# GQA attention: value products grouped four query tiles at a time, with the extra probability buffers, weight-stream placement and one router bank rearranged to suit

A Trainium2 kernel in Tile, reviewed for correctness before it was run.

## The reference

~~~python
import math
import jax, jax.numpy as jnp
from jax import lax
import numpy as np
D_MODEL = 1024
BATCH = 1
SEQ = 512
DEPTH = 1
GRID_W = 64
HEAD_DIM = 64
NA_HEADS = 8
NA_KH_MAX = 8
NA_KW = 16
NA_QBLK = 16
NA_BAND = 2 * NA_KW
NA_W = NA_HEADS * HEAD_DIM
GQA_HEADS = 8
GQA_KV_HEADS = 2
GQA_QBLK = 128
ROPE_THETA = 10000.0
GQA_Q_W = GQA_HEADS * HEAD_DIM
GQA_KV_W = GQA_KV_HEADS * HEAD_DIM
MEM_TOKENS = 256
MEM_HEADS = 4
MEM_HEAD_DIM = 128
MEM_W = MEM_HEADS * MEM_HEAD_DIM
N_BRANCH = 3
BRANCH_WIDTH = 512
GATE_W = N_BRANCH * D_MODEL
IN_W = 3 * NA_W + GQA_Q_W + 2 * GQA_KV_W + MEM_W + GATE_W
N_EXPERTS = 16
EC_CAPACITY_FACTOR = 2
D_FF_EXPERT = 1024
LN_EPS = 1e-5
RMS_EPS = 1e-6
DN_ALPHA = (2 * DEPTH) ** 0.25
DN_BETA = (8 * DEPTH) ** -0.25
NEG_INF = -1e30
kernel_name = "hybrid_natten_gqa_mem_ec_moe_deepnorm"
def _split_points():
    sizes = (NA_W, NA_W, NA_W, GQA_Q_W, GQA_KV_W, GQA_KV_W, MEM_W)
    return tuple(int(v) for v in np.cumsum(sizes))
def layer_norm(x, g, b):
    xf = x.astype(jnp.float32)
    mu = jnp.mean(xf, axis=-1, keepdims=True)
    var = jnp.mean(jnp.square(xf - mu), axis=-1, keepdims=True)
    return ((xf - mu) * lax.rsqrt(var + LN_EPS) * g.astype(jnp.float32) + b.astype(jnp.float32)).astype(x.dtype)
def rms_norm(x, g):
    xf = x.astype(jnp.float32)
    ms = jnp.mean(jnp.square(xf), axis=-1, keepdims=True)
    return (xf * lax.rsqrt(ms + RMS_EPS) * g.astype(jnp.float32)).astype(x.dtype)
def axial_rope_tables(seq_len):
    t = jnp.arange(seq_len)
    row = (t // GRID_W).astype(jnp.float32)
    col = (t % GRID_W).astype(jnp.float32)
    half = HEAD_DIM // 2
    inv = ROPE_THETA ** (-jnp.arange(0, half, 2, dtype=jnp.float32) / half)
    ang = jnp.concatenate([row[:, None] * inv, col[:, None] * inv], axis=-1)
    return jnp.cos(ang), jnp.sin(ang)
def apply_rope(x, cos, sin):
    xf = x.astype(jnp.float32)
    x1, x2 = xf[..., 0::2], xf[..., 1::2]
    c, s = cos[None, :, None, :], sin[None, :, None, :]
    out = jnp.stack([x1 * c - x2 * s, x1 * s + x2 * c], axis=-1).reshape(x.shape)
    return out.astype(x.dtype)
def neighbourhood_attention(q, k, v, rpb):
    S, H, dh = q.shape
    rows = S // GRID_W
    kh = min(NA_KH_MAX, rows)
    ncb = GRID_W // NA_QBLK
    qg = q.reshape(rows, ncb, NA_QBLK, H, dh)
    kg = k.reshape(rows, GRID_W, H, dh)
    vg = v.reshape(rows, GRID_W, H, dh)
    r = jnp.arange(rows)
    row_start = jnp.clip(r - kh // 2, 0, rows - kh)
    key_rows = row_start[:, None] + jnp.arange(kh)
    cb = jnp.arange(ncb)
    band_start = jnp.clip(cb * NA_QBLK - NA_KW // 2, 0, GRID_W - NA_BAND)
    key_cols = band_start[:, None] + jnp.arange(NA_BAND)
    ri = key_rows[:, None, :, None]
    ci = key_cols[None, :, None, :]
    k_blk = kg[ri, ci]
    v_blk = vg[ri, ci]
    qcol = cb[:, None] * NA_QBLK + jnp.arange(NA_QBLK)
    col_start = jnp.clip(qcol - NA_KW // 2, 0, GRID_W - NA_KW)
    kc = key_cols[:, None, :]
    in_win = (kc >= col_start[:, :, None]) & (kc < col_start[:, :, None] + NA_KW)
    dr = key_rows - r[:, None]
    dc = jnp.clip(kc - qcol[:, :, None] + NA_KW - 1, 0, 2 * NA_KW - 2)
    bias = rpb[:, (dr + NA_KH_MAX - 1)[:, None, None, :, None], dc[None, :, :, None, :]]
    scores = jnp.einsum('rcqhd,rckwhd->hrcqkw', qg, k_blk,
                        preferred_element_type=jnp.float32) * (1.0 / math.sqrt(dh))
    scores = jnp.where(in_win[None, None, :, :, None, :], scores + bias.astype(jnp.float32), NEG_INF)
    p = jax.nn.softmax(scores, axis=(-2, -1))
    out = jnp.einsum('hrcqkw,rckwhd->rcqhd', p.astype(v.dtype), v_blk)
    return out.reshape(S, H * dh)
def gqa_attention(q, k, v, q_gain, k_gain, cos, sin):
    q = apply_rope(rms_norm(q, q_gain), cos, sin)
    k = apply_rope(rms_norm(k, k_gain), cos, sin)
    B, S, Hq, dh = q.shape
    hkv = k.shape[2]
    grp = Hq // hkv
    nblk = S // GQA_QBLK
    qb = q.reshape(B, nblk, GQA_QBLK, hkv, grp, dh).transpose(1, 0, 3, 4, 2, 5)
    scale = 1.0 / math.sqrt(dh)
    def block(qi):
        s = jnp.einsum('bkgqd,bskd->bkgqs', qi, k, preferred_element_type=jnp.float32) * scale
        p = jax.nn.softmax(s, axis=-1)
        return jnp.einsum('bkgqs,bskd->bqkgd', p.astype(v.dtype), v)
    out = lax.map(block, qb)
    return out.transpose(1, 0, 2, 3, 4, 5).reshape(B, S, Hq * dh)
def memory_attention(q, mk, mv):
    B, S, H, dm = q.shape
    s = jnp.einsum('bshd,bmhd->bhsm', q, mk, preferred_element_type=jnp.float32) * (1.0 / math.sqrt(dm))
    p = jax.nn.softmax(s, axis=-1)
    return jnp.einsum('bhsm,bmhd->bshd', p.astype(mv.dtype), mv).reshape(B, S, H * dm)
def expert_choice_ffn(x, w_router, w_gate_up, w_down):
    B, T, D = x.shape
    cap = EC_CAPACITY_FACTOR * T // N_EXPERTS
    logits = jnp.einsum('btd,de->bte', x, w_router, preferred_element_type=jnp.float32)
    aff = jax.nn.softmax(logits, axis=-1)
    gate, idx = lax.top_k(jnp.swapaxes(aff, 1, 2), cap)
    bidx = jnp.arange(B)[:, None, None]
    xs = x[bidx, idx]
    h = jnp.einsum('becd,edf->becf', xs, w_gate_up)
    hg, hu = jnp.split(h, 2, axis=-1)
    ye = jnp.einsum('becf,efd->becd', jax.nn.silu(hg) * hu, w_down)
    ye = ye * gate[..., None].astype(ye.dtype)
    return jnp.zeros_like(x).at[bidx, idx].add(ye)
def setup_inputs(seed: int = 0) -> dict:
    key = jax.random.key(seed)
    ks = jax.random.split(key, 20)
    def nrm(k, shape, scale):
        return jax.random.normal(k, shape, jnp.float32) * scale
    return {
        "x": nrm(ks[0], (BATCH, SEQ, D_MODEL), 1.0),
        "mem": nrm(ks[1], (BATCH, MEM_TOKENS, D_MODEL), 1.0),
        "w_in": nrm(ks[2], (DEPTH, D_MODEL, IN_W), D_MODEL ** -0.5),
        "b_gate": nrm(ks[3], (DEPTH, GATE_W), 0.1),
        "na_rpb": nrm(ks[4], (DEPTH, NA_HEADS, 2 * NA_KH_MAX - 1, 2 * NA_KW - 1), 0.05),
        "gqa_q_gain": 1.0 + nrm(ks[5], (DEPTH, HEAD_DIM), 0.1),
        "gqa_k_gain": 1.0 + nrm(ks[6], (DEPTH, HEAD_DIM), 0.1),
        "w_mem_kv": nrm(ks[7], (DEPTH, D_MODEL, 2 * MEM_W), D_MODEL ** -0.5),
        "w_branch": nrm(ks[8], (DEPTH, N_BRANCH, BRANCH_WIDTH, D_MODEL), BRANCH_WIDTH ** -0.5),
        "w_out": nrm(ks[9], (DEPTH, D_MODEL, D_MODEL), D_MODEL ** -0.5 * DN_BETA),
        "ln1_g": 1.0 + nrm(ks[10], (DEPTH, D_MODEL), 0.1),
        "ln1_b": nrm(ks[11], (DEPTH, D_MODEL), 0.02),
        "w_router": nrm(ks[12], (DEPTH, D_MODEL, N_EXPERTS), D_MODEL ** -0.5),
        "w_gate_up": nrm(ks[13], (DEPTH, N_EXPERTS, D_MODEL, 2 * D_FF_EXPERT), D_MODEL ** -0.5),
        "w_down": nrm(ks[14], (DEPTH, N_EXPERTS, D_FF_EXPERT, D_MODEL), D_FF_EXPERT ** -0.5 * DN_BETA),
        "ln2_g": 1.0 + nrm(ks[15], (DEPTH, D_MODEL), 0.1),
        "ln2_b": nrm(ks[16], (DEPTH, D_MODEL), 0.02),
    }
def reference(x, mem, w_in, b_gate, na_rpb, gqa_q_gain, gqa_k_gain, w_mem_kv, w_branch, w_out,
              ln1_g, ln1_b, w_router, w_gate_up, w_down, ln2_g, ln2_b):
    B, S, D = x.shape
    M = mem.shape[1]
    cos, sin = axial_rope_tables(S)
    for l in range(DEPTH):
        z = jnp.einsum('bsd,df->bsf', x, w_in[l])
        q_na, k_na, v_na, q_g, k_g, v_g, q_m, gate_logits = jnp.split(z, _split_points(), axis=-1)
        rpb = na_rpb[l]
        y_na = lax.map(lambda qkv: neighbourhood_attention(qkv[0], qkv[1], qkv[2], rpb),
                       (q_na.reshape(B, S, NA_HEADS, HEAD_DIM),
                        k_na.reshape(B, S, NA_HEADS, HEAD_DIM),
                        v_na.reshape(B, S, NA_HEADS, HEAD_DIM)))
        y_gqa = gqa_attention(q_g.reshape(B, S, GQA_HEADS, HEAD_DIM),
                              k_g.reshape(B, S, GQA_KV_HEADS, HEAD_DIM),
                              v_g.reshape(B, S, GQA_KV_HEADS, HEAD_DIM),
                              gqa_q_gain[l], gqa_k_gain[l], cos, sin)
        mkv = jnp.einsum('bmd,df->bmf', mem, w_mem_kv[l])
        mk, mv = jnp.split(mkv, 2, axis=-1)
        y_mem = memory_attention(q_m.reshape(B, S, MEM_HEADS, MEM_HEAD_DIM),
                                 mk.reshape(B, M, MEM_HEADS, MEM_HEAD_DIM),
                                 mv.reshape(B, M, MEM_HEADS, MEM_HEAD_DIM))
        branches = jnp.stack([y_na, y_gqa, y_mem], axis=2)
        proj = jnp.einsum('bsgk,gkd->bsgd', branches, w_branch[l])
        gates = jax.nn.sigmoid(gate_logits + b_gate[l]).reshape(B, S, N_BRANCH, D)
        merged = jnp.sum(gates * proj, axis=2)
        mix = jnp.einsum('bsd,de->bse', merged, w_out[l])
        x = layer_norm(DN_ALPHA * x + mix, ln1_g[l], ln1_b[l])
        ffn = expert_choice_ffn(x, w_router[l], w_gate_up[l], w_down[l])
        x = layer_norm(DN_ALPHA * x + ffn, ln2_g[l], ln2_b[l])
    return x
_drawn_inputs = setup_inputs
def setup_inputs(seed=0):
    import zlib
    import numpy as np
    out = dict(_drawn_inputs(seed))
    spreads = {}
    factors = {'b_gate': 8.0,
     'na_rpb': 26.693,
     'gqa_q_gain': 8.0,
     'gqa_k_gain': 8.0,
     'ln1_b': 2.799,
     'ln2_b': 2.869}
    for name, (base, spread) in spreads.items():
        noise = np.random.default_rng([zlib.crc32(name.encode()), seed]).standard_normal(out[name].shape)
        drawn = base * np.exp(spread * noise) if base else spread * noise
        out[name] = __import__('jax').numpy.asarray(drawn.astype(out[name].dtype))
    for name, factor in factors.items():
        out[name] = (out[name] * factor).astype(out[name].dtype)
    return out
~~~

## The kernel before

This version passed the check below.

Parts that the change does not touch are left out, as marked.

~~~python
import math
from contextlib import ExitStack
import concourse.bass as bass
import concourse.tile as tile
from concourse import mybir
from concourse.masks import make_identity
from concourse._compat import with_exitstack
F32 = mybir.dt.float32
F32R = mybir.dt.float32r
F16 = mybir.dt.float16
I32 = mybir.dt.int32
AF = mybir.ActivationFunctionType
ALU = mybir.AluOpType
AX = mybir.AxisListType
PSUM = bass.MemoryType.PSUM
P = 128
D = 1024
S = 512
KD = 8
NT = 4
NEXP = 16
CAP = 64
DN_ALPHA = 2.0 ** 0.25
LN_EPS = 1e-5
RMS_EPS = 1e-6
NEG = -1e30
RSQRT_SEED = float(0x5F3759DF)
RSQRT_SEED_NEG = float(0x5F3759DF - (1 << 30) - (1 << 22))
N_UNITS = 74
RING = ("E0", "A2", "A3", "A0", "A1", "B0", "B1", "A8", "P", "PT", "A4", "raw", "G0a", "G0b", "G1a", "N", "X", "lo", "A7", "G1b", "Ma",
        "Mb", "VS", "bf")
ONCE = ("G1a", "G1b", "lo")
LEAVE = {"VS": 9, "bf": 9, "Mb": 11}
LAST_ROWS = "Mb"
PAIRED = {"X": ("lo2", "hi3"), "N": ("hiB", "hm")}
N_EARLY = 12
HOMES = {30: "E0", 31: "A5", 32: "A6", 33: "bf", N_UNITS - 1: "A7"}
X_SCALE = 1024.0
A_SCALE = 16384.0
@with_exitstack
def layer_kernel(ctx: ExitStack, tc: tile.TileContext, xt, xn, first0, wu, bgate, rpb, gains, wrt,
                 lnp, lnt, wgu, wdn, csn, nmask, tri, iota, out, dbg=None):
    nc = tc.nc
    dbg = dbg or {}
    def dump(name, ap):
        if name in dbg:
            nc.sync.dma_start(dbg[name], ap)
    cp = ctx.enter_context(tc.tile_pool(name="cp", bufs=1))
    rp = ctx.enter_context(tc.tile_pool(name="rp", bufs=1))
    sp = ctx.enter_context(tc.tile_pool(name="sp", bufs=4))
    ps = ctx.enter_context(tc.tile_pool(name="ps", bufs=1, space=PSUM))
    ctx.enter_context(tc.manual_schedule())
    def R(tag, shape, name, dt=F32, bufs=None):
        return rp.tile(shape, dt, name=name, tag=tag, bufs=bufs)
    PS_BUFS = {"mm": 3, "S0": 1, "S1": 1, "T0": 1, "T1": 1, "Y": 1}
    class Halves:
        def __init__(self, a, b):
            self.t = (a, b)
        def __getitem__(self, ix):
            k = ix[1]
            if isinstance(k, slice):
                h = k.start // 4
                k = slice(k.start - 4 * h, k.stop - 4 * h)
            else:
                h, k = divmod(k, 4)
            return self.t[h][(ix[0], k) + tuple(ix[2:])]
    def RH(tag, name, dt=F32R):
        return Halves(*(R(tag + c, [P, 4, S], name + c, dt) for c in "ab"))
    turn = {"S": 0, "T": 0}
    def PB(tag, name, shape=(P, 512), ix=None):
        if tag in turn:
            if ix is None:
                ix = turn[tag]
                turn[tag] = 1 - ix
            tag += str(ix)
        return ps.tile(list(shape), F32, name=name, tag=tag, bufs=PS_BUFS[tag])
    def small(shape, name, dt=F32, bufs=2):
        return sp.tile(shape, dt, name=name, tag=name, bufs=bufs)
    def hi_lo(hi, lo, src):
        nc.scalar.copy(hi, src)
        nc.vector.tensor_tensor(lo, src, hi.bitcast(F32), op=ALU.subtract)
    def rsqrt(y, v, hv, a):
        rsqrt_seed(y, v, hv)
        rsqrt_steps(y, hv, a)
    def rsqrt_seed(y, v, hv):
        nc.vector.tensor_scalar(y.bitcast(I32), v.bitcast(I32), -0.5, RSQRT_SEED, op0=ALU.mult, op1=ALU.add)
        nc.vector.tensor_scalar(hv, v, -0.5, None, op0=ALU.mult)
    def rsqrt_steps(y, hv, a):
        for _ in range(3):
            nc.vector.tensor_tensor(a, y, y, op=ALU.mult)
            nc.vector.tensor_tensor(a, a, hv, op=ALU.mult)
            nc.vector.scalar_tensor_tensor(y, a, 1.5, y, op0=ALU.add, op1=ALU.mult)
    def rsqrt_col(var, scale):
        v, hv, y, a = (small([P, 1], n) for n in ("rq_v", "rq_h", "rq_y", "rq_a"))
        nc.gpsimd.tensor_scalar(v, var, scale, LN_EPS, op0=ALU.mult, op1=ALU.add)
        nc.gpsimd.tensor_scalar(hv, v, -0.5, None, op0=ALU.mult)
        nc.gpsimd.tensor_scalar(y.bitcast(I32), v.bitcast(I32), -0.5, RSQRT_SEED, op0=ALU.mult, op1=ALU.add)
        for _ in range(3):
            nc.gpsimd.tensor_scalar(a, y, hv, y, op0=ALU.mult, op1=ALU.mult)
            nc.gpsimd.tensor_scalar(y, a, 1.5, y, op0=ALU.add, op1=ALU.mult)
        return y
    twins = {}
    def twin(tag, dt=F32):
        if tag not in twins:
            twins[tag] = [R(tag, [P, 2, 1024], f"{tag}_twin", dt), 0]
# ... lines 106 to 110 left out
    class Stream:
        AHEAD_DMA = 2
# ... lines 113 to 118 left out
        def _dma(self):
            i = self.nd
            if 2 <= i < 10:
                if i % 2 == 0:
                    self.wide = R(("A7", "A8", "B0", "B1")[i // 2 - 1], [P, 2, 1024], f"raw{i}")
                t = self.wide[:, i % 2]
            else:
                t = twin("raw")
            nc.sync.dma_start(t, wu[i])
            self.raw[i] = t
# ... lines 129 to 131 left out
        def _split(self):
# ... lines 133 to 135 left out
            raw = self.raw.pop(i)
            if i in HOMES:
                both = R(HOMES[i], [P, 2, 1024], f"whl{i}", F32R)
                hi, lo = both[:, 0], both[:, 1]
            else:
# ... lines 141 to 145 left out
        def prefetch(self, n=2):
            while self.ns < min(N_UNITS, self.used + n):
                self._split()
            while self.nd < min(N_UNITS, self.ns + self.AHEAD_DMA):
                self._dma()
        def take(self, n=1):
# ... lines 152 to 156 left out
    def lo_tile(i):
        if i % 3 == 2:
            return R("lo2", [P, 1024], f"wlo{i}", F32R)
        return twin("lo", F32R)
    after = {}
    ws = Stream()
    fr = [R(t, [P, 2, 768], f"first{j}") for j, t in enumerate(("A2", "Ma"))]
    fh = [R(t, [P, 2, 768], f"firsth{j}", F32R) for j, t in enumerate(("A3", "E0"))]
    fl = [R(t, [P, 2, 768], f"firstl{j}", F32R) for j, t in enumerate(("A4", "Mb"))]
    def first_part(t, k, o, n):
# ... lines 167 to 193 left out
    ident = cp.tile([P, P], F32, name="ident")
# ... lines 195 to 202 left out
    gain_t = consts[:, 256:384].rearrange("p (a d) -> p a d", a=2)
    nc.sync.dma_start(gain_t, bass.AP(tensor=gains.tensor, offset=gains.offset, ap=[[0, P], [64, 2], [1, 64]]))
    nc.gpsimd.tensor_scalar(gain_t[:, 0], gain_t[:, 0], 0.125, None, op0=ALU.mult)
    mask_t = consts[:, 384:480].rearrange("p (a d) -> p a d", a=3)
# ... lines 207 to 210 left out
    iota_t = cp.tile([P, CAP + 48], F32, name="iota_t")[:, :CAP]
    nc.sync.dma_start(iota_t, iota)
    lnT = cp.tile([P, 5, KD], F32, name="lnT")
    nc.sync.dma_start(lnT[:, :2], lnt)
    gT = cp.tile([P, KD], F32, name="gT")
# ... lines 216 to 246 left out
    ST = {}
    def g_mem():
        ST["A5"] = R("A5", [P, 2, 1024], "mkzs")
        ST["A6"] = R("A6", [P, 2, 1024], "mvzs")
        mk = R("bf", [P, 2, 4, 256], "mkT", F32R)
        mv = ST["A6"][:, 0].rearrange("p (m f) -> p m f", m=2)
        qm = [R(t, [P, 4, S], f"qmT{t}", F32R) for t in ("A2", "Ma")]
        ST.update(mkT=mk, mv=mv, qmT=qm)
# ... lines 255 to 356 left out
    def g_gqa():
        kk = R("A7", [P, 4, S], "kk", F32R)
        b1t = R("B1", [P, 2, 1024], "vgt")
        vg = b1t[:, 0, :512].rearrange("p (m f) -> p m f", m=NT)
        ST.update(khh=kk[:, 0:2], klo=kk[:, 2:4], vg=vg, qs=(R("A4", [P, 4, S], "qs0", F32R), R("A8", [P, 4, S], "qs1", F32R)),
                  rope=(R("VS", [P, 1024], "ropesq"), b1t[:, 1]), zr=R("B0", [P, 2, 1024], "ropeout"))
        for q in range(3):
            us = ws.take(2)
            zs = ST["A5" if q % 2 else "A6"][:, 1, :512 if q == 0 else 1024].rearrange("p (m c) -> p m c", m=NT)
            for m in range(NT):
                acc = PB("mm", f"gq{q}{m}")
# ... lines 368 to 451 left out
                    q = st[:, h]
                    nc.scalar.activation(q[hb:hb + 64], src, AF.Copy, scale=0.125)
                    nc.vector.scalar_tensor_tensor(q[lb:lb + 64], src, 0.125, q[hb:hb + 64].bitcast(F32),
                                                   op0=ALU.mult, op1=ALU.subtract)
                else:
                    k = st[:, 2 + h]
                    nc.scalar.copy(k[hb:hb + 64], src)
                    nc.scalar.copy(k[lb:lb + 64], src)
                    for o in (hb, lb):
                        nc.vector.tensor_tensor(klo[o:o + 64, h], src, k[o:o + 64].bitcast(F32), op=ALU.subtract)
    def g_na_gates():
        sg = [R("A4", [P, 4, S], "sg0"), R("A7", [P, 4, S], "sg1")]
        ST["sg"] = sg
        for j in range(8):
            ev = gate_piece(0, j, sg[j // 4][:, j % 4])
            yield
            ev()
    def recip_norm(pt, sm, heads):
        rc = small([P, 2], "rc")
        nc.vector.reciprocal(rc, sm)
        for h in range(2):
            nc.vector.tensor_scalar(heads(h), heads(h), rc[:, h:h + 1], None, op0=ALU.mult)
    class MemUnit:
        GROUP = 1
        def __init__(self, hp, m):
            self.hp, self.m = hp, m
        def S(self):
            self.s = PB("S", f"ms{self.hp}{self.m}", (P, 2, 256))
            for h in range(2):
                hh = 2 * self.hp + h
                qh, ql = (t[:, hh, self.m * P:(self.m + 1) * P] for t in ST["qmT"])
                kh, kl = (ST["mkT"][:, i, hh] for i in range(2))
                nc.tensor.matmul(self.s[:, h], qh, kh, start=True, stop=False)
                nc.tensor.matmul(self.s[:, h], qh, kl, start=False, stop=False)
                nc.tensor.matmul(self.s[:, h], ql, kh, start=False, stop=True)
        def soft(self):
            self.p = twin("P")[:, :512].rearrange("p (h c) -> p h c", h=2)
            nm = small([P, 2], "nm")
            self.sm = small([P, 2], "sm")
            nc.vector.tensor_reduce(nm, self.s, axis=AX.X, op=ALU.max, negate=True)
            for h in range(2):
                nc.scalar.activation(self.p[:, h], self.s[:, h], AF.Exp, bias=nm[:, h:h + 1],
                                     accum_out=self.sm[:, h:h + 1])
        def norm(self):
            recip_norm(self.p, self.sm, lambda h: self.p[:, h])
        def T(self):
            self.t = PB("T", f"mt{self.hp}{self.m}", (P, 4, P))
            for i in range(4):
                nc.tensor.transpose(self.t[:, i], self.p[:, i // 2, (i % 2) * P:(i % 2 + 1) * P], ident)
        def tev(self):
            self.pt = twin("PT")[:, :512].rearrange("p (k c) -> p k c", k=4)
            nc.vector.tensor_copy(self.pt, self.t)
        def PV(self, _):
            self.y = PB("Y", f"my{self.hp}{self.m}", (P, 2, P))
            for h in range(2):
                hh = 2 * self.hp + h
                for kc in range(2):
                    nc.tensor.matmul(self.y[:, h], ST["mv"][:, kc, hh * P:(hh + 1) * P], self.pt[:, 2 * h + kc],
                                     start=(kc == 0), stop=(kc == 1))
        def yev(self, _):
            yh, yl = ST["y2"]
            d = (slice(None), slice(2 * self.hp, 2 * self.hp + 2), slice(self.m * P, (self.m + 1) * P))
            hi_lo(yh[d], yl[d], self.y)
    class GqaUnit:
        GROUP = 2
        def __init__(self, hp, m):
            self.hp, self.m = hp, m
        def S(self):
            self.s = []
            for h in range(2):
                g = self.hp // 2
                tok = slice(self.m * P, (self.m + 1) * P)
                q = ST["qs"][g][:, 2 * (self.hp % 2) + h, tok]
                s = PB("S", f"gs{self.hp}{self.m}{h}")
                nc.tensor.matmul(s, q, ST["khh"][:, g], start=True, stop=False)
                nc.tensor.matmul(s, q, ST["klo"][:, g], start=False, stop=True)
                self.s.append(s)
        def soft(self):
            self.p = twin("P").rearrange("p (h c) -> p h c", h=2)
            self.sm = small([P, 2], "sm")
            nm = small([P, 2], "nm")
            for h in range(2):
                nc.vector.tensor_reduce(nm[:, h:h + 1], self.s[h], axis=AX.X, op=ALU.max, negate=True)
                nc.scalar.activation(self.p[:, h], self.s[h], AF.Exp, bias=nm[:, h:h + 1],
                                     accum_out=self.sm[:, h:h + 1])
        def norm(self):
            recip_norm(self.p, self.sm, lambda h: self.p[:, h])
        def T(self):
            self.t = []
            for h in range(2):
                t = PB("T", f"gt{self.hp}{self.m}{h}", (P, 4, P))
                for kc in range(4):
                    nc.tensor.transpose(t[:, kc], self.p[:, h, kc * P:(kc + 1) * P], ident)
                self.t.append(t)
        def tev(self):
            self.pt = twin("PT").rearrange("p (h k c) -> p h k c", h=2, k=4)
            nc.vector.tensor_copy(self.pt[:, 0], self.t[0])
            nc.scalar.copy(self.pt[:, 1], self.t[1])
        def PV(self, group):
            self.y = PB("Y", f"gy{self.hp}{self.m}")
            kvh = self.hp // 2
            for j, u in enumerate(group):
                for kc in range(4):
                    for h in range(2):
                        nc.tensor.matmul(self.y[h * 64:h * 64 + 64, j * P:(j + 1) * P],
                                         ST["vg"][:, kc, kvh * 64:kvh * 64 + 64], u.pt[:, h, kc],
                                         start=(kc == 0), stop=(kc == 3))
        def yev(self, group):
            yh, yl = ST["y1"]
            n = len(group) * P
            d = (slice(None), self.hp, slice(self.m * P, self.m * P + n))
            hi_lo(yh[d], yl[d], self.y[:, :n])
    def na_bias(hp):
        bf = R("bf", [P, 2, 8, 48], f"bf{hp}")
        for bq in range(2):
            for c in range(8):
                p0 = bq * 64 + c
                nc.sync.dma_start(bf[p0:p0 + 57:8], bass.AP(
                    tensor=rpb.tensor, offset=rpb.offset + 2 * hp * 8 * 63 + 15 - 8 * bq - c,
                    ap=[[64 * 63, 8], [63, 16], [1, 48]]))
        bm = R("A8" if hp % 2 == 0 else "B1", [P, 2, 3, 256], f"bm{hp}")
        for ty in range(3):
            for h in range(2):
                nc.gpsimd.tensor_tensor(
                    bm[:, h, ty].rearrange("p (b r c) -> p r b c", b=4, r=8),
                    bf[:, h, :, 16 - 8 * ty:48 - 8 * ty].rearrange("p r (b c) -> p r b c", b=4),
                    mask_t[:, ty, None, :].to_broadcast([P, 8, 32]).rearrange("p r (b c) -> p r b c", b=4),
                    op=ALU.add)
        ST[f"bm{hp}"] = bm
    class NaUnit:
        BLK = (0, 1, 3, 4)
        GROUP = 2
        def __init__(self, hp, cp2):
            self.hp, self.cp2 = hp, cp2
            self.id = f"{hp}{cp2}"
        def S(self):
            self.s = [PB("S", f"ns{self.id}{h}", (P, 2, 256)) for h in range(2)]
            for i in range(2):
                cb = 2 * self.cp2 + i
                k0 = self.BLK[cb] * 64
                q = [ST["nqk"][:, h, cb * P:(cb + 1) * P] for h in range(2)]
                for h in range(2):
                    nc.tensor.matmul(self.s[h][:, i], q[h], ST["nqk"][:, 2 + h, k0:k0 + 256], start=True, stop=False)
                for h in range(2):
                    nc.tensor.matmul(self.s[h][:, i], q[h], ST["nklo"][:, h, k0:k0 + 256], start=False, stop=True)
        def soft(self):
            self.p = twin("P").rearrange("p (h i c) -> p h i c", h=2, i=2)
            nm = small([P, 2, 2], "nm4")
            self.sm = small([P, 2, 2], "sm4")
            bm = ST[f"bm{self.hp}"]
            for h in range(2):
                nc.vector.tensor_tensor(self.p[:, h], self.s[h], bm[:, h, self.cp2:self.cp2 + 2], op=ALU.add)
                nc.vector.tensor_reduce(nm[:, h], self.p[:, h], axis=AX.X, op=ALU.max, negate=True)
                for i in range(2):
                    nc.scalar.activation(self.p[:, h, i], self.p[:, h, i], AF.Exp, bias=nm[:, h, i:i + 1],
                                         accum_out=self.sm[:, h, i:i + 1])
        def norm(self):
            rc = small([P, 2, 2], "rc4")
            nc.vector.reciprocal(rc, self.sm)
            for h in range(2):
# ... lines 612 to 619 left out
        def tev(self):
            self.pt = twin("PT").rearrange("p (h k c) -> p h k c", h=2, k=4)
            nc.vector.tensor_copy(self.pt[:, 0], self.t[0])
            nc.scalar.copy(self.pt[:, 1], self.t[1])
        def PV(self, group):
            self.y = PB("Y", f"ny{self.id}", (P, 4, P))
            for u in group:
                u.products(self.y[:, 2 * (u.cp2 - self.cp2):])
        def products(self, y):
            for i in range(2):
                cb = 2 * self.cp2 + i
                for kc in range(2):
# ... lines 632 to 635 left out
                    for h in range(2):
                        hh = 2 * self.hp + h
                        nc.tensor.matmul(y[h * 64:h * 64 + 64, i], vt[:, hh * 64:hh * 64 + 64],
                                         self.pt[:, h, 2 * i + kc], start=(kc == 0), stop=(kc == 1))
        def yev(self, group):
            yh, yl = ST["y0"]
# ... lines 642 to 644 left out
    class Attn:
# ... lines 646 to 651 left out
        def step(self):
            u = self.units.pop(0) if self.units else None
            a, b = self.last, self.ready
            if u is None and a is None and not b:
                return False
            if b and len(b) < b[0].GROUP and (u or a):
                b = []
            if u:
                u.S()
            if b and b[0].GROUP > 1:
                b[0].PV(b)
            if a:
                a.T()
            if b and b[0].GROUP == 1:
                b[0].PV(b)
            if u:
# ... lines 668 to 685 left out
        for _ in gen:
            acc += every
            while acc >= 1.0:
                acc -= 1.0
                at.step()
            if bg:
                bg.pop(0)()
    class Ring:
        def __init__(self):
            self.order = []
            for e in range(NEXP):
                lead = {NEXP - 2: 3, NEXP - 1: 1}.get(e, 4)
                self.order += [("gu", e, k) for k in range(lead)]
                if e:
                    self.order += [("dn", e - 1, k) for k in range(4)]
                self.order += [("gu", e, k) for k in range(lead, KD)]
            self.order += [("dn", NEXP - 1, k) for k in range(4)]
            self.free = list(RING)
            self.n = 0
            self.t = {}
            self.tag = {}
            self.leave = {t: self.order.index(("gu", e, 0)) for t, e in LEAVE.items()}
        def load(self):
            i = self.n
            kind, e, k = key = self.order[i]
            tag = self.tag[key] = self.free.pop(0)
            if kind == "gu":
                src = wgu[e, k * P:(k + 1) * P, :].rearrange("p (j n) -> p j n", j=2)
            else:
                src = wdn[e, k].rearrange("p (j n) -> p j n", j=2)
            if tag in PAIRED:
                t = [R(g, [P, D], f"{kind}{e}_{k}_{j}") for j, g in enumerate(PAIRED[tag])]
            else:
                full = R(tag, [P, 2, D], f"{kind}{e}_{k}")
                t = [full[:, j] for j in range(2)]
            if tag in PAIRED or i == len(self.order) - 1:
                for j in range(2):
                    nc.sync.dma_start(t[j], src[:, j])
            else:
                nc.sync.dma_start(full, src)
            self.t[key] = t
            self.n += 1
        def upto(self, n):
            while self.free and self.n < min(n, len(self.order)):
                self.load()
        def more(self, limit):
            self.upto(min(limit, self.n + 1))
        def get(self, *key):
            return self.t.pop(key)
        def done(self, *key):
            tag = self.tag.pop(key)
            if tag not in ONCE and not (tag in LEAVE and self.order.index(key) >= self.leave[tag]):
                self.free.append(tag)
            self.upto(len(self.order))
    ring = Ring()
    for i in range(7):
        after[N_UNITS - 14 + i] = [lambda: ring.more(7)]
    run(g_mem())
    ST["y2"] = (R("A0", [P, 4, S], "ymh", F32R), R("A1", [P, 4, S], "yml", F32R))
    at.add([MemUnit(hp, m) for hp in range(2) for m in range(NT)])
    run(g_gqa(), 0.85)
    at.drain()
    dump("ymh", ST["y2"][0].bitcast(F32))
    ST["y1"] = (R("A2", [P, 4, S], "ygh", F32R), R("A3", [P, 4, S], "ygl", F32R))
    at.add([GqaUnit(hp, m) for hp in range(4) for m in range(NT)])
    run(g_branch(2, True), 1.0, 4)
    run(g_na_v(), 1.0)
    at.drain()
    na_bias(0)
    run(g_na_qk(0))
    at.add([NaUnit(0, i) for i in range(2)])
    dump("vg", ST["vg"]); dump("v_na", ST["v_na"])
    dump("ygh", ST["y1"][0].bitcast(F32))
    ST["y0"] = (R("A5", [P, 4, S], "ynh", F32R), R("A6", [P, 4, S], "ynl", F32R))
    def between(jp):
        while at.units:
            at.step()
        if jp < 3:
            na_bias(jp + 1)
            yield from g_na_qk(jp + 1)
            at.add([NaUnit(jp + 1, i) for i in range(2)])
    run(g_branch(1, False, between), 0.5)
    rt = R("bf", [P, 32, 64], "rt")
    aff, pos = (cp.tile([P, NT, NEXP], F32, name=n) for n in ("aff", "pos"))
    wr_t = rt[:, 12:14].rearrange("p a (k e) -> p (a k) e", e=NEXP)
    nc.sync.dma_start(wr_t, wrt)
    lnr = rt[:32, 14:16].rearrange("p a b -> p (a b)")
    nc.sync.dma_start(lnr, lnp.rearrange("a (j n) -> (a j) n", n=P))
    top = rt[:48, 16]
    msk = rt[:, 18].bitcast(F16).rearrange("p (m a e) -> p m a e", m=NT, a=2)
    ones_h = rt[:, 19].bitcast(F16)
    id32 = cp.tile([64, 32], F32R, name="id32")
    lnhl = cp.tile([64, P], F32R, name="lnhl")
    def ln_split():
        for i in (0, 32):
            nc.scalar.copy(id32[i:i + 32], ident[i:i + 32, i:i + 32])
        hi_lo(lnhl[0:32], lnhl[32:64], lnr)
    cnt = rt[:, 2:4].rearrange("p a (m e) -> p m a e", m=NT)
    st_all = rt[:, 5:7].rearrange("p a b -> p (a b)")[:, :96].rearrange("p (m q s) -> p m q s", m=NT, q=4)
    ones_f = rt[:, 7:9].rearrange("p a b -> p (a b)")
    nc.gpsimd.memset(ones_f, 1.0)
    lgA = rt[:, 9].rearrange("p (m e) -> p m e", m=NT)
    rb = rt[:, 10][:, :NEXP]
    wsum = rt[:, 10][:, NEXP:3 * NEXP].rearrange("p (a e) -> p a e", a=2)
    nc.gpsimd.memset(ones_h, 1.0)
    wg_t = rt[:, 2:4].rearrange("p a (k e) -> p (a k) e", e=NEXP)
    wb_t = rt[:, 0:2].rearrange("p a (k e) -> p (a k) e", e=NEXP)
    wg_g = rt[:, 27:31].rearrange("p a b -> p (a b)").rearrange("p (k e) -> p k e", e=32)
    nc.gpsimd.memset(wg_g, 0.0)
    fold = rt[:, 31, :NEXP]
    wps = []
    def router_scale():
        nc.vector.tensor_reduce(fold, ident.rearrange("p (j e) -> p e j", e=32)[:, :NEXP], axis=AX.X, op=ALU.add)
        for i, w in enumerate((wg_t, wb_t)):
            nc.vector.tensor_tensor(w, wr_t, lnT[:, i, :, None].to_broadcast([P, KD, NEXP]), op=ALU.mult)
            nc.vector.tensor_reduce(wsum[:, i], w.rearrange("p k e -> p e k"), axis=AX.X, op=ALU.add)
    def router_sums():
        wps.append(PB("mm", "wps")[:, :2 * NEXP])
        nc.tensor.matmul(wps[0], ones_f, wsum.rearrange("p a e -> p (a e)"), start=True, stop=True)
    def router_centre():
        nc.vector.tensor_copy(rb, wps[0][:, NEXP:])
        nc.vector.scalar_tensor_tensor(wg_g[:, :, :NEXP], wps[0][:, None, :NEXP].to_broadcast([P, KD, NEXP]), -1.0 / D, wg_t,
                                       op0=ALU.mult, op1=ALU.add)
    bg.extend([lambda: None, router_scale, lambda: None, router_sums, router_centre, ln_split])
    run(g_na_gates(), 1.0)
    at.drain()
    dump("ynh", ST["y0"][0].bitcast(F32))
    dump("macc", ST["macc"])
    mhl = [R(t, [P, 2, KD, P], f"mhl{m}", F32R) for m, t in enumerate(("G0a", "G0b", "G1a", "G1b"))]
# ... lines 815 to 838 left out
    for i, f in enumerate((lambda: load_x1(0), lambda: load_x1(1), lambda: ring.more(8), lambda: ring.more(9),
                           lambda: ring.more(10))):
        after[N_UNITS - 5 + i] = [f]
    run(g_na_proj())
    a01, a23 = (rt[:48, i:j].rearrange("p a b -> p (a b)") for i, j in ((22, 24), (24, 27)))
    nc.gpsimd.memset(a01, 0.0)
    nc.gpsimd.memset(a23, 0.0)
    XT, LG = {}, {}
# ... lines 847 to 853 left out
            nc.tensor.transpose(tp[:, j], x1(m)[:, k * P:(k + 1) * P], ident)
            XT[m, k] = t[:, j]
        nc.scalar.copy(t, tp)
    lgt = R("t", [P, NT, P], "lgT")
    lgT = {(m, 0): lgt[:, m] for m in range(NT)}
    lgT.update({(m, 4): rt[:, r:r + 2].rearrange("p a b -> p (a b)") for m, r in enumerate((0, 2, 12))})
    def r_groups(m, k0):
        gp = PB("mm", f"lgt{m}{k0}")[:, :P]
        for j in range(4):
            nc.tensor.matmul(gp[32 * j:32 * j + 32], wg_g[:, k0 + j], XT.pop((m, k0 + j)), start=True, stop=True)
        nc.scalar.copy(lgT[m, k0], gp)
    def r_fold(m):
        LG[m] = PB("mm", f"lg{m}")
        for k0 in (0, 4):
            nc.tensor.matmul(LG[m][:, :NEXP], lgT[m, k0], fold, start=(k0 == 0), stop=(k0 == 4))
    def r_rest(m, k0, n):
        if k0 == 4:
            LG[m] = PB("mm", f"lg{m}")
            nc.tensor.matmul(LG[m][:, :NEXP], lgT[m, 0], fold, start=True, stop=False)
        for k in range(k0, k0 + n):
            nc.tensor.matmul(LG[m][:, :NEXP], XT.pop((m, k)), wg_g[:, k, :NEXP], start=False, stop=(k == 7))
    def wo_evac(m, acc, c0, n, q):
        x = x1(m)[:, c0:c0 + n]
        nc.vector.scalar_tensor_tensor(x, x, 2.0 * DN_ALPHA, acc[:, :n], op0=ALU.mult, op1=ALU.add)
        nc.vector.bn_stats(st_all[:, m, q], x)
    def row_scale(ms, nq):
        c = slice(ms[0], ms[-1] + 1)
        for m in ms:
            nc.vector.bn_aggr(mvs[:, m], st_all[:, m, :nq])
        yield
        hv, y, a = rs_h[:, c], rs_y[:, c], rs_a[:, c]
        nc.vector.tensor_scalar(hv, mvs[:, c, 1], 4.0 * LN_EPS, -0.5, op0=ALU.add, op1=ALU.mult)
        yield
        nc.vector.tensor_scalar(y.bitcast(I32), hv.bitcast(I32), -0.5, RSQRT_SEED_NEG, op0=ALU.mult, op1=ALU.add)
        yield
        for i in range(3):
            if len(ms) == 1:
                nc.vector.tensor_scalar(a, y, hv, y, op0=ALU.mult, op1=ALU.mult)
                yield
                nc.vector.tensor_scalar(y, a, 1.5, y, op0=ALU.add, op1=ALU.mult)
            else:
                nc.vector.tensor_tensor(a, y, y, op=ALU.mult)
                nc.vector.tensor_tensor(a, a, hv, op=ALU.mult)
                yield
                nc.vector.scalar_tensor_tensor(y, a, 1.5, y, op0=ALU.add, op1=ALU.mult)
            yield
    def affinity(ms):
        ex = {m: LG[m][:, NEXP:2 * NEXP] for m in ms}
        for m in ms:
            nc.vector.scalar_tensor_tensor(lgA[:, m], LG.pop(m)[:, :NEXP], rs_y[:, m:m + 1], rb, op0=ALU.mult,
                                           op1=ALU.add)
        c = slice(ms[0], ms[-1] + 1)
        nc.vector.tensor_reduce(nmx[:, c], lgA[:, c], axis=AX.X, op=ALU.max, negate=True)
        for m in ms:
            nc.scalar.activation(ex[m], lgA[:, m], AF.Exp, bias=nmx[:, m:m + 1], accum_out=sme[:, m:m + 1])
        yield
        nc.vector.reciprocal(rce[:, c], sme[:, c])
        for m in ms:
            nc.vector.scalar_tensor_tensor(aff[:, m], ex[m], rce[:, m:m + 1], ones_f[:, :NEXP], op0=ALU.mult, op1=ALU.mult)
        yield
    def r_back(m):
        if m == 3:
            nc.tensor.transpose(fresh[:NEXP, 64:], aff[:, m], ident)
            return
        ap = PB("T" if m == 2 else "Y", f"ap{m}")
        nc.tensor.transpose(ap[:NEXP, :P], aff[:, m], ident)
        nc.scalar.copy(fresh[32:32 + NEXP, 64:] if m == 2 else a01[32 * m:32 * m + NEXP], ap[:NEXP, :P])
    nb_t, r13 = rt[:, 21, :NT], rt[:, 21, 8:8 + NT]
    def norm_cols(ms):
        c = slice(ms[0], ms[-1] + 1)
        nc.gpsimd.tensor_scalar(r13[:, c], rs_y[:, c], X_SCALE, None, op0=ALU.mult)
        for m in ms:
            nc.gpsimd.tensor_scalar(nb_t[:, m:m + 1], mvs[:, m, 0:1], r13[:, m:m + 1], -1.0, op0=ALU.mult, op1=ALU.mult)
    def x1_norm(m):
        nc.scalar.activation(x1(m), x1(m), AF.Identity, bias=nb_t[:, m:m + 1], scale=r13[:, m:m + 1])
        nc.scalar.copy(XH[:, m], x1(m))
        for h in range(2):
            c = slice(h * 512, h * 512 + 512)
            nc.gpsimd.tensor_tensor(XL[:, m, c], x1(m)[:, c], XH[:, m, c], op=ALU.subtract)
    XH, XL = (R(t, [P, NT, D], f"x{t}", F16) for t in ("A5", "A6"))
    def wo_part(acc, m, u, kp, c, n, hooks={}):
        h, lo = (x.rearrange("p (k c) -> p k c", k=2) for x in u)
        for k in range(2):
            kk = 2 * kp + k
            hooks.get(kk, lambda: None)()
            nc.tensor.matmul(acc, mhl[m][:, 0, kk], h[:, k, c:c + n], start=(kk == 0), stop=False)
            nc.tensor.matmul(acc, mhl[m][:, 0, kk], lo[:, k, c:c + n], start=False, stop=False)
            nc.tensor.matmul(acc, mhl[m][:, 1, kk], h[:, k, c:c + n], start=False, stop=(kk == KD - 1))
    accs = [PB(("mm", "mm", "mm", "Y")[m], f"wo{m}") for m in range(NT)]
    for kp in range(4):
        u, = ws.take()
        ws.prefetch(2)
        for m in range(NT):
            wo_part(accs[m], m, u, kp, 0, 512)
            if kp == 3:
                wo_evac(m, accs[m], 0, 512, 0)
                if m == 3:
                    r_groups(0, 0)
                    r_groups(1, 0)
                if m:
                    r_transpose(m - 1, 0)
    us = ws.take(2)
    ws.prefetch(2)
    us += ws.take(2)
    ring.upto(N_EARLY + 3)
    def w_rest(m, c, n, q, hooks={}):
        acc = PB("S", f"woc{m}{c}")
        for kp in range(4):
            wo_part(acc[:, :n], m, us[kp], kp, c, n, hooks)
        wo_evac(m, acc, 512 + c, n, q)
    def rounds(src, lead, dst, back):
        for r in range(8):
            win = src[:, lead - 8 * (r + 1) if lead else 0:]
            b = 56 - 8 * r if back else 8 * r
            t = fresh[:, b:b + 8] if back and r == 0 else dst[:, b:b + 8]
            old = fresh[:, 56:] if lead and r == 0 else win
            nc.vector.max(out=t, in_=old)
            yield
            if r < 7:
                nc.vector.match_replace(out=win, in_to_replace=t, in_values=old, imm_value=-1.0)
                yield
    def steps(*gens):
        for g in gens:
            next(g, None)
    def all_of(g):
        for _ in g:
            pass
    def keep_warm(n, bank="T"):
        warm2 = PB(bank, "warm2")
# ... lines 983 to 1053 left out
    aff3 = cp.tile([P, NT, NEXP, 3], F16, name="aff3")
    id16 = cp.tile([P, P], F16, name="id16")
    nc.scalar.copy(id16, ident)
    dump("pos", pos)
    OH, XS, GW = {}, {}, {}
    E = NEXP - 1
# ... lines 1060 to 1110 left out
    GU, HT, YP = {}, {}, {}
# ... lines 1112 to 1178 left out
    GT = {}
# ... lines 1180 to 1186 left out
    ACC = {}
# ... lines 1188 to 1229 left out
    HALVES = [(slice(o * 64, o * 64 + 64), slice(o * 512, o * 512 + 512)) for o in range(2)]
    def last_tables():
        row, tab = (R(t, [P, 2, D], n) for t, n in zip(("VS", "bf"), ("ln2row", "last")))
        ST.update(g2=row[:, 0], b2=row[:, 1], gB=tab[:, 0, :512], bB=tab[:, 0, 512:], junk=tab[:, 1, :512],
                  pair=tab[:, 1, 512:640], diff=tab[:, 1, 640:768],
# ... lines 1235 to 1325 left out
    def last_rows(h, hT):
# ... lines 1327 to 1348 left out
        nc.gpsimd.indirect_dma_start(out.rearrange("p m (h n) -> (p m h) n", h=2),
                                     bass.IndirectOffsetOnAxis(ap=ST["rowat"], axis=0), x, None,
                                     bounds_check=2 * S - 1, oob_is_err=False)
    onehot(0)
# ... lines 1353 to 1441 left out
def _prep(inp):
# ... lines 1443 to 1475 left out
    units += [wide(w_out, o * 512, kp) for o in range(2) for kp in range(4)]
    assert len(units) == N_UNITS
    t = np.arange(512)
    b, r, c = t // 64, (t // 8) % 8, t % 8
# ... lines 1480 to 1514 left out
_ORDER = ("xt", "xn", "first0", "wu", "bgate", "rpb", "gains", "wrt", "lnp", "lnt", "wgu", "wdn", "csn", "nmask", "tri", "iota")
def kernel(**inputs):
# ... lines 1517 to 1522 left out
    for name in _ORDER:
        a = np.ascontiguousarray(prep[name])
        arrays[f"in_{name}"] = a
        args.append(nc.dram_tensor(f"in_{name}", a.shape, mybir.dt.from_np(a.dtype), kind="ExternalInput").ap())
    args.append(nc.dram_tensor("out_0", (128, 4, 1024), F32, kind="ExternalOutput").ap())
# ... lines 1528 to 1533 left out
~~~

## The change

The grouped-query attention now collects all four query tiles of a head pair before its value products, so one full PSUM bank is filled and evacuated per head pair instead of two half banks. The transposed probabilities of tiles 2 and 3 get their own space in the `bf` slot, which is idle between the memory keys and the neighbourhood bias. Weight unit 33 gives up that slot and goes through the ordinary hi/lo rotation. The router's second back-transpose moves to a T bank so that it need not queue behind the first one in Y.

~~~diff
--- before.py
+++ after.py
@@ -33,9 +33,9 @@
 LEAVE = {"VS": 9, "bf": 9, "Mb": 11}
 LAST_ROWS = "Mb"
 PAIRED = {"X": ("lo2", "hi3"), "N": ("hiB", "hm")}
 N_EARLY = 12
-HOMES = {30: "E0", 31: "A5", 32: "A6", 33: "bf", N_UNITS - 1: "A7"}
+HOMES = {30: "E0", 31: "A5", 32: "A6", N_UNITS - 1: "A7"}
 X_SCALE = 1024.0
 A_SCALE = 16384.0
 @with_exitstack
 def layer_kernel(ctx: ExitStack, tc: tile.TileContext, xt, xn, first0, wu, bgate, rpb, gains, wrt,
@@ -512,9 +512,9 @@
             yh, yl = ST["y2"]
             d = (slice(None), slice(2 * self.hp, 2 * self.hp + 2), slice(self.m * P, (self.m + 1) * P))
             hi_lo(yh[d], yl[d], self.y)
     class GqaUnit:
-        GROUP = 2
+        GROUP = 4
         def __init__(self, hp, m):
             self.hp, self.m = hp, m
         def S(self):
             self.s = []
@@ -543,9 +543,10 @@
                 for kc in range(4):
                     nc.tensor.transpose(t[:, kc], self.p[:, h, kc * P:(kc + 1) * P], ident)
                 self.t.append(t)
         def tev(self):
-            self.pt = twin("PT").rearrange("p (h k c) -> p h k c", h=2, k=4)
+            pt = ST["pt"][self.m - 2] if self.m > 1 else twin("PT")
+            self.pt = pt.rearrange("p (h k c) -> p h k c", h=2, k=4)
             nc.vector.tensor_copy(self.pt[:, 0], self.t[0])
             nc.scalar.copy(self.pt[:, 1], self.t[1])
         def PV(self, group):
             self.y = PB("Y", f"gy{self.hp}{self.m}")
@@ -746,8 +747,10 @@
     run(g_gqa(), 0.85)
     at.drain()
     dump("ymh", ST["y2"][0].bitcast(F32))
     ST["y1"] = (R("A2", [P, 4, S], "ygh", F32R), R("A3", [P, 4, S], "ygl", F32R))
+    more_pt = R("bf", [P, 2, 1024], "more_pt")
+    ST["pt"] = [more_pt[:, i] for i in range(2)]
     at.add([GqaUnit(hp, m) for hp in range(4) for m in range(NT)])
     run(g_branch(2, True), 1.0, 4)
     run(g_na_v(), 1.0)
     at.drain()
@@ -914,9 +917,9 @@
     def r_back(m):
         if m == 3:
             nc.tensor.transpose(fresh[:NEXP, 64:], aff[:, m], ident)
             return
-        ap = PB("T" if m == 2 else "Y", f"ap{m}")
+        ap = PB("T" if m else "Y", f"ap{m}")
         nc.tensor.transpose(ap[:NEXP, :P], aff[:, m], ident)
         nc.scalar.copy(fresh[32:32 + NEXP, 64:] if m == 2 else a01[32 * m:32 * m + NEXP], ap[:NEXP, :P])
     nb_t, r13 = rt[:, 21, :NT], rt[:, 21, 8:8 + NT]
     def norm_cols(ms):
~~~

## The check

The check is the build for the chip, then a run in the instruction-level simulator with its race detector on. The run must end, and the outputs must be finite and agree with the reference within bounds. The ways it can end:

A. it passes
B. a data race: two accesses to the same memory (SBUF, PSUM or DRAM) that nothing orders, a PSUM bank conflict among them
C. a semaphore race: a wait that different increments can meet, or an increment or clear that is not ordered with a wait and can change what the wait sees
D. deadlock or hang: instructions wait on each other for ever, whether the build finds the cycle, the simulator stops, or the run times out
E. NaN or inf turns up in an output or on the way
F. wrong values: finite, but they differ from the reference by more than the check allows
G. a read of memory that was never written or still holds another tile's data, or an access out of bounds
H. the build refuses the kernel: no space, an operand or instruction that the hardware rules do not allow, or a check of the builder such as low-precision accumulation
I. the chip stops the program with an error

## The review, before the run

**Group bookkeeping.** In `Attn.step`, `if b and len(b) < b[0].GROUP and (u or a): b = []` holds a short group back. Number the GQA units U0 to U15. U0 is transposed at step 1 and U3 at step 4, and the group [U0..U3] is multiplied at step 5. At the end U15 is transposed with three units ready; the next step has neither `u` nor `a` and flushes all four. `at.drain()` before and after keeps Mem, GQA and NA units out of one group. Sixteen units make four whole groups, each with one `hp`, so `kvh` and the `yev` column start (m = 0) are right.

**Probability buffers.** Four `pt` must live together. Tiles m = 0 and 1 call `twin("PT")` twice per head pair, so they always get opposite halves. Tiles m = 2 and 3 get `more_pt[:, 0]` and `more_pt[:, 1]`. The next writer of a PT half is U4's `tev`. At step 5, `b[0].PV(b)` is issued before `a.T()`, so the reads precede the overwrite in program order and Tile orders the engines. Each half is [P, 1024], which matches `h=2, k=4, c=128`, and is F32 like the twin.

**The `bf` slot.** The order is now `mkT`, `more_pt`, `bf0`. The last reader of `mkT` is a MemUnit `S`, before the drain that precedes `more_pt`. The last reader of `more_pt` is the last GQA `PV`, issued before `na_bias(0)`. The size is 8 KiB per partition, the same as `mkT`. Leaving 33 in `HOMES` would have put a second tile in this slot while GQA units still ran beside `g_na_v`; the change removes that entry.

**Unit 33 in the rotation.** This deserves the least trust, because `g_na_v` and the hi allocation are not shown. Counting columns of `w_in`, units 30 to 33 look like the four NA value units, all probably live together. Units 30 to 32 keep their homes. Unit 33 has 33 % 3 = 0 and takes a `lo` twin half, 34 takes the other half, 35 takes `lo2`, and 36 returns to 33's half. The default `prefetch(2)` after taking 33 splits only 34 and 35, so three buffers suffice. A prefetch of three inside `g_na_v` would also split 36 while 33 is still to be read, but every visible call uses two. The tail of the stream has the same shape: 70, 71 and 72 in the rotation and 73 at home. Earlier twin users, 27 and 28, should be consumed by then.

**Y bank.** `self.y` is [P, 512] F32, exactly one 2 KiB bank. The columns `j * P` reach 512 at j = 3. The two heads write partitions 0–63 and 64–127, which are different quadrants. Within one quadrant the four j groups run one after another, so a `start` clears only the bits of finished groups; the Trainium skill's PSUM page says the data stay. `yev` reads all 512 columns, all written. The next group's `PV` follows this `yev`.

**Router bank.** `r_back(1)` now takes `PB("T")`, which adds one toggle and swaps T0 and T1 afterwards. That matters only if a long-lived T tile or an explicit `ix` is mixed in. The visible T users among the router steps, `r_back` and `r_transpose`, write and evacuate at once. `fresh` outlives `r_back(2)`, which itself draws from T, and `keep_warm` defaults to T, so `fresh` is probably in Y or mm. Y now has one tile fewer before it. The copy into `a01[32:48]` is unchanged.

**Safe.** P twin halves, `sm`/`nm` counts and T banks per GQA unit are untouched. `y1` is read only after the drain. No arithmetic changes order within an output element, so the numerics are as before.

Chances: A 0.81, B 0.02, C 0.01, D 0.06, E 0.01, F 0.04, G 0.03, H 0.02, I 0.00.

Forecast: A

## The result

The version passed the check. It also gave the right result on a Trainium2 chip.

## An earlier try

An earlier version of this change deadlocked:

~~~text
DeadlockException: Deadlock detected!
Tile whl33_2009 (needed by I-2010, InstTensorCopy from kernel.py::80) is waiting for a slot of tag 'bf' of pool 'rp' (bufs=1); all of that tag's slots are held by more_pt_1166.
If the tiles on a line above must be live at the same time, raise bufs= for their tag or give some of them another tag.
  line 1531, in kernel: with tile.TileContext(nc) as tc:
~~~

From that version to this one:

~~~diff
--- before.py
+++ after.py
@@ -28,19 +28,19 @@
 RSQRT_SEED_NEG = float(0x5F3759DF - (1 << 30) - (1 << 22))
 N_UNITS = 74
 RING = ("E0", "A2", "A3", "A0", "A1", "B0", "B1", "A8", "P", "PT", "A4", "raw", "G0a", "G0b", "G1a", "N", "X", "lo", "A7", "G1b", "Ma",
         "Mb", "VS", "bf")
 ONCE = ("G1a", "G1b", "lo")
 LEAVE = {"VS": 9, "bf": 9, "Mb": 11}
 LAST_ROWS = "Mb"
 PAIRED = {"X": ("lo2", "hi3"), "N": ("hiB", "hm")}
 N_EARLY = 12
-HOMES = {30: "E0", 31: "A5", 32: "A6", 33: "bf", N_UNITS - 1: "A7"}
+HOMES = {30: "E0", 31: "A5", 32: "A6", N_UNITS - 1: "A7"}
 X_SCALE = 1024.0
 A_SCALE = 16384.0
 @with_exitstack
 def layer_kernel(ctx: ExitStack, tc: tile.TileContext, xt, xn, first0, wu, bgate, rpb, gains, wrt,
                  lnp, lnt, wgu, wdn, csn, nmask, tri, iota, out, dbg=None):
     nc = tc.nc
     dbg = dbg or {}
     def dump(name, ap):
         if name in dbg:
~~~

## Which parts matter

Each of these was run through the same check:

- the change without its part at lines 37 to 37 (from `HOMES = {30: "E0", 31: "A5", 32: "A6", 33: "bf", N_UNITS - 1: "A7"}`) of the kernel before: deadlocked ("DeadlockException: Deadlock detected! / Tile whl33_2009 (needed by I-2010, InstTensorCopy from kernel.py::80) is waiting for a slot of tag 'bf' of pool 'rp' (bufs=1); all of that tag's slots are held by more_pt_1166. / If the tiles on a line above must be live at the same time, raise bufs= for their tag or give some of them another tag.")
- the change without its part at lines 516 to 516 (from `GROUP = 2`) of the kernel before: passed the check
- the change without its part at lines 547 to 547 (from `self.pt = twin("PT").rearrange("p (h k c) -> p h k c", h=2, k=4)`) of the kernel before: gave wrong values ("output 0 (1, 512, 1024): relative error 2.597e-01 (under 2e-2 is asked for); farthest at (0, 405, 733): -1.3194353580474854 for 0.6358032822608948")

## Why

**The `bf` slot.** This place decides the case. The tag `bf` of pool `rp` has one buffer, and `more_pt = R("bf", [P, 2, 1024], "more_pt")` makes GQA a user of `bf` between `mkT` and `bf0`. Its last reader is the `PV` of the last GQA group, and that is issued before `na_bias(0)` asks for `bf`. `mkT` is last read by Mem units, which are drained before `more_pt` is made. The three tiles therefore follow each other in code order, and Tile can pass the slot along.

The earlier try kept `33: "bf"` in `HOMES`, and the run without that part gives the same message. In code order `more_pt` is made first, and its first write is the `tev` of a tile with m > 1. The copy into `whl33` comes later. For the build to deadlock, some accesses to `more_pt` must come later still. That fits GQA units stepped in between the weight units: they write `more_pt` again through `nc.scalar.copy(self.pt[:, 1], self.t[1])` and read it in `PV`. The waiter is the copy into `whl33`. The holder is `more_pt`, which cannot be released until work behind that copy has run. The build reports that this wait never ends. Taking 33 out of `HOMES` removes the waiter. Which step splits unit 33 lies in lines left out, so its exact place is not settled.

**Unit 33 without its home.** It now takes its lo part from `lo_tile`. 33 % 3 is 0, so it gets a half of the `lo` twin; 34 gets the other half, 35 gets `lo2`, and 36 comes back to 33's half. The final version and the run with `GROUP = 2` both pass with 33 in the rotation, so nothing overwrites it too early. A longer prefetch was not run, and the lines that call `lo_tile` and allocate the hi part are left out above.

**Four probabilities alive at once.** With `GROUP = 4`, `PV` reads `u.pt` of four units after all four have been written. Tiles 0 and 1 use the two halves of the `PT` twin. Tiles 2 and 3 use `ST["pt"][self.m - 2]`. Without that line the run gave wrong values, relative error 2.597e-01. The twin has two halves, so the `tev` of tile 2 writes over tile 0's half and tile 3 over tile 1's. The product then puts tile 2's attention into column block 0 and tile 3's into block 1. All accesses are ordered and all bytes are written, and they belong to one tile, so no race or stale-tile read is reported. The numbers are simply another tile's.

**The next overwrite.** U4's `tev` writes a `PT` half again. In `step`, `b[0].PV(b)` stands before `a.T()`, so the product of U0 to U3 is issued before U4 is even transposed. A `tev` of U4 issued before that product, not run, would put U4's data under U0's columns.

**Group size.** With `GROUP = 2` and the rest of the change in place, the check passes. `yev` writes `len(group) * P` columns, so both sizes fill `y1`. Sizes 2 and 4 thus both work, provided each member has its own buffer; a group must also stay within one `hp` and within the 512 columns of `self.y`.

**The Y bank.** `self.y` is [P, 512] F32, one 2 KiB bank. The two heads write different partition quadrants, and the j groups run one after another. By the Trainium skill's PSUM page a group's start clears bits and not data, so finished columns stay.

**Not settled.** The change of `r_back(1)` to a T bank was not run alone. The runs show only that it does no harm together with the rest.

## On a chip

The Trainium skill's PSUM page says accumulate bits persist from the previous kernel on that core and that a mistake in start flags gives wrong numbers with no error. Here every accumulation group of the GQA `PV` opens with `start=(kc == 0)`, and this version was also run on a Trainium2 chip with the right result.

## The review in hindsight

The forecast was right. The deciding step was following the `bf` slot through its owners and noting "Leaving 33 in `HOMES` would have put a second tile in this slot while GQA units still ran"; the earlier try and the part-left-out run confirm exactly that clash. The count of `pt` buffers, two twin halves plus two in `more_pt`, is confirmed by the wrong-values run.

One point stays open: the review places the clash "beside `g_na_v`", and the lines that tell where unit 33 is split are left out. It also did not say that the clash would show as a deadlock at build. The place it trusted least, unit 33 in the rotation, was closed partly with "should be consumed"; two passing runs now support it.

## What to carry to other kernels

When a pipeline groups more steps before it consumes them, count the buffers that must live together: four results in two rotating halves of one tile gave wrong values here, with no race or stale-read report. When a tile is put into a single-buffer slot, list every other user of that tag over its whole life, prefetched weights included, because a user that falls between the holder's first write and last read can deadlock the build. Growing the group needs the added buffers, but not the other way round: with the old group size and the rest of the change in place, the kernel also passed.
